# Second feed-forward block: how the last hidden pair's spill to DRAM is issued (queue and time of the store of `u`)

A Trainium2 kernel in Tile, reviewed for correctness before it was run.

## The reference

~~~python
import jax, jax.numpy as jnp
from jax import lax
import numpy as np
D_MODEL = 1024
BATCH = 1
SEQ = 512
DEPTH = 1
N_META = 16
D_FF = 2816
RET_HEADS = 4
RET_DK = 256
RET_DV = 512
RET_CHUNK = 128
ATT_HEADS = 8
ATT_DH = 128
IDX_HEADS = 8
IDX_DH = 64
TOPK_MAX = 256
DSA_QBLOCK = 32
ROPE_THETA = 10000.0
EPS = 1e-6
RET_QK = RET_HEADS * RET_DK
RET_V = RET_HEADS * RET_DV
ATT_W = ATT_HEADS * ATT_DH
IDX_Q = IDX_HEADS * IDX_DH
IN_SPLITS = (RET_QK, RET_QK, RET_V, RET_V, ATT_W, ATT_W, ATT_W, IDX_Q, IDX_DH, IDX_HEADS, D_MODEL, D_MODEL)
D_IN = sum(IN_SPLITS)
kernel_name = 'hybrid_retention_dsa_macaron'
def rmsnorm(x, g):
    xf = x.astype(jnp.float32)
    y = xf * lax.rsqrt(jnp.mean(xf * xf, axis=-1, keepdims=True) + EPS)
    return (y * g.astype(jnp.float32)).astype(x.dtype)
def rope(x, pos):
    d = x.shape[-1]
    inv_freq = ROPE_THETA ** (-jnp.arange(0, d, 2, dtype=jnp.float32) / d)
    ang = pos.astype(jnp.float32)[:, None] * inv_freq[None, :]
    cos = jnp.cos(ang)[:, None, :]
    sin = jnp.sin(ang)[:, None, :]
    xf = x.astype(jnp.float32)
    x1, x2 = xf[..., : d // 2], xf[..., d // 2:]
    return jnp.concatenate([x1 * cos - x2 * sin, x2 * cos + x1 * sin], axis=-1).astype(x.dtype)
def swiglu(u, w_gate, w_up, w_down):
    return (jax.nn.silu(u @ w_gate) * (u @ w_up)) @ w_down
def retention(q, k, v):
    out_dtype = v.dtype
    q, k, v = (a.astype(jnp.float32) for a in (q, k, v))
    B, H, T, _ = q.shape
    C = RET_CHUNK
    n = (T - N_META) // C
    log_g = jnp.log1p(-(2.0 ** (-5.0 - jnp.arange(H, dtype=jnp.float32))))
    def decay_matrix(c):
        i = jnp.arange(c, dtype=jnp.float32)
        diff = i[:, None] - i[None, :]
        return jnp.where(diff >= 0, jnp.exp(log_g[:, None, None] * jnp.maximum(diff, 0.0)), 0.0)
    qm, km, vm = q[:, :, :N_META], k[:, :, :N_META], v[:, :, :N_META]
    y_meta = jnp.einsum('bhqk,bhke->bhqe', jnp.einsum('bhqd,bhkd->bhqk', qm, km) * decay_matrix(N_META), vm)
    zeta_m = jnp.exp(log_g[:, None] * (N_META - 1.0 - jnp.arange(N_META, dtype=jnp.float32)))
    state0 = jnp.einsum('bhkd,bhke->bhde', km * zeta_m[..., None], vm)
    d_in = decay_matrix(C)
    pos_c = jnp.arange(C, dtype=jnp.float32)
    xi = jnp.exp(log_g[:, None] * (pos_c + 1.0))[..., None]
    zeta = jnp.exp(log_g[:, None] * (C - 1.0 - pos_c))[..., None]
    g_chunk = jnp.exp(log_g * C)[:, None, None]
    def to_chunks(a):
        return a[:, :, N_META:].reshape(B, H, n, C, a.shape[-1]).transpose(2, 0, 1, 3, 4)
    def step(state, qkv):
        qc, kc, vc = qkv
        inner = jnp.einsum('bhqk,bhke->bhqe', jnp.einsum('bhqd,bhkd->bhqk', qc, kc) * d_in, vc)
        cross = jnp.einsum('bhqd,bhde->bhqe', qc, state) * xi
        state = g_chunk * state + jnp.einsum('bhkd,bhke->bhde', kc * zeta, vc)
        return state, inner + cross
    _, y_chunks = lax.scan(step, state0, (to_chunks(q), to_chunks(k), to_chunks(v)))
    y_real = y_chunks.transpose(1, 2, 0, 3, 4).reshape(B, H, n * C, v.shape[-1])
    y = jnp.concatenate([y_meta, y_real], axis=2)
    y = y * lax.rsqrt(jnp.mean(y * y, axis=-1, keepdims=True) + EPS)
    return y.astype(out_dtype)
def dsa_attention(q, k, v, qi, ki, wi, k_top):
    B, T, H, dh = q.shape
    nb = -(-T // DSA_QBLOCK)
    t_pad = nb * DSA_QBLOCK
    pad = t_pad - T
    def blocks(a):
        a = jnp.pad(a, [(0, 0), (0, pad)] + [(0, 0)] * (a.ndim - 2))
        return a.reshape((B, nb, DSA_QBLOCK) + a.shape[2:]).swapaxes(0, 1)
    pos_blocks = jnp.arange(t_pad, dtype=jnp.int32).reshape(nb, DSA_QBLOCK)
    key_pos = jnp.arange(T, dtype=jnp.int32)
    meta_pos = jnp.arange(N_META, dtype=jnp.int32)
    k_meta, v_meta = k[:, :N_META], v[:, :N_META]
    scale = ATT_DH ** -0.5
    idx_scale = (IDX_DH ** -0.5) * (IDX_HEADS ** -0.5)
    gather = jax.vmap(lambda a, i: a[i])
    def one_block(args):
        qb, qib, wib, tq = args
        rel = jax.nn.relu(jnp.einsum('bqhd,bsd->bqhs', qib, ki))
        score = jnp.einsum('bqh,bqhs->bqs', wib, rel).astype(jnp.float32) * idx_scale
        admissible = (key_pos[None, :] >= N_META) & (key_pos[None, :] <= tq[:, None])
        score = jnp.where(admissible[None], score, -jnp.inf)
        _, sel = lax.top_k(score, k_top)
        sel_ok = (sel >= N_META) & (sel <= tq[None, :, None])
        k_sel = gather(k, sel)
        v_sel = gather(v, sel)
        s_meta = jnp.einsum('bqhd,bmhd->bhqm', qb, k_meta).astype(jnp.float32) * scale
        s_meta = jnp.where((meta_pos[None, :] <= tq[:, None])[None, None], s_meta, -jnp.inf)
        s_sel = jnp.einsum('bqhd,bqkhd->bhqk', qb, k_sel).astype(jnp.float32) * scale
        s_sel = jnp.where(sel_ok[:, None], s_sel, -jnp.inf)
        p = jax.nn.softmax(jnp.concatenate([s_meta, s_sel], axis=-1), axis=-1).astype(v.dtype)
        return (jnp.einsum('bhqm,bmhd->bqhd', p[..., :N_META], v_meta)
                + jnp.einsum('bhqk,bqkhd->bqhd', p[..., N_META:], v_sel))
    out = lax.map(one_block, (blocks(q), blocks(qi), blocks(wi), pos_blocks))
    return out.swapaxes(0, 1).reshape(B, t_pad, H, dh)[:, :T]
def hybrid_mixer(u, pos, k_top, w_in, w_ret_out, w_att_out, w_mix_out):
    B, T, _ = u.shape
    proj = u @ w_in
    offs = [int(o) for o in np.cumsum(IN_SPLITS)[:-1]]
    rq, rk, rv, rg, aq, ak, av, iq, ik, iw, g_ret, g_att = jnp.split(proj, offs, axis=-1)
    rq = rope(rq.reshape(B, T, RET_HEADS, RET_DK), pos)
    rk = rope(rk.reshape(B, T, RET_HEADS, RET_DK), pos) * (RET_DK ** -0.5)
    rv = rv.reshape(B, T, RET_HEADS, RET_DV)
    yr = retention(rq.transpose(0, 2, 1, 3), rk.transpose(0, 2, 1, 3), rv.transpose(0, 2, 1, 3))
    yr = yr.transpose(0, 2, 1, 3).reshape(B, T, RET_V)
    yr = (jax.nn.silu(rg) * yr) @ w_ret_out
    aq = rope(aq.reshape(B, T, ATT_HEADS, ATT_DH), pos)
    ak = rope(ak.reshape(B, T, ATT_HEADS, ATT_DH), pos)
    av = av.reshape(B, T, ATT_HEADS, ATT_DH)
    iq = rope(iq.reshape(B, T, IDX_HEADS, IDX_DH), pos)
    ik = rope(ik.reshape(B, T, 1, IDX_DH), pos)[:, :, 0]
    ya = dsa_attention(aq, ak, av, iq, ik, iw, k_top).reshape(B, T, ATT_W) @ w_att_out
    merged = jax.nn.sigmoid(g_ret) * yr + jax.nn.sigmoid(g_att) * ya
    return merged @ w_mix_out
def setup_inputs(seed: int = 0) -> dict:
    key = jax.random.key(seed)
    ks = jax.random.split(key, 16)
    f32 = jnp.float32
    def dense(k, fan_in, fan_out):
        return jax.random.normal(k, (DEPTH, fan_in, fan_out), f32) * fan_in ** -0.5
    def gain(k, shape):
        return 1.0 + 0.02 * jax.random.normal(k, shape, f32)
    return {
        'x': jax.random.normal(ks[0], (BATCH, SEQ, D_MODEL), f32),
        'meta_tokens': jax.random.normal(ks[1], (N_META, D_MODEL), f32),
        'ffn1_norm': gain(ks[2], (DEPTH, D_MODEL)),
        'ffn1_w_gate': dense(ks[3], D_MODEL, D_FF),
        'ffn1_w_up': dense(ks[4], D_MODEL, D_FF),
        'ffn1_w_down': dense(ks[5], D_FF, D_MODEL),
        'mix_norm': gain(ks[6], (DEPTH, D_MODEL)),
        'w_in': dense(ks[7], D_MODEL, D_IN),
        'w_ret_out': dense(ks[8], RET_V, D_MODEL),
        'w_att_out': dense(ks[9], ATT_W, D_MODEL),
        'w_mix_out': dense(ks[10], D_MODEL, D_MODEL),
        'ffn2_norm': gain(ks[11], (DEPTH, D_MODEL)),
        'ffn2_w_gate': dense(ks[12], D_MODEL, D_FF),
        'ffn2_w_up': dense(ks[13], D_MODEL, D_FF),
        'ffn2_w_down': dense(ks[14], D_FF, D_MODEL),
        'final_norm': gain(ks[15], (D_MODEL,)),
    }
def reference(x, meta_tokens, ffn1_norm, ffn1_w_gate, ffn1_w_up, ffn1_w_down, mix_norm, w_in, w_ret_out, w_att_out, w_mix_out, ffn2_norm, ffn2_w_gate, ffn2_w_up, ffn2_w_down, final_norm):
    B, L, D = x.shape
    k_top = min(TOPK_MAX, L // 4)
    meta = jnp.broadcast_to(meta_tokens.astype(x.dtype)[None], (B, N_META, D))
    h = jnp.concatenate([meta, x], axis=1)
    pos = jnp.arange(h.shape[1], dtype=jnp.int32)
    for l in range(DEPTH):
        h = h + 0.5 * swiglu(rmsnorm(h, ffn1_norm[l]), ffn1_w_gate[l], ffn1_w_up[l], ffn1_w_down[l])
        h = h + hybrid_mixer(rmsnorm(h, mix_norm[l]), pos, k_top, w_in[l], w_ret_out[l], w_att_out[l], w_mix_out[l])
        h = h + 0.5 * swiglu(rmsnorm(h, ffn2_norm[l]), ffn2_w_gate[l], ffn2_w_up[l], ffn2_w_down[l])
    y = rmsnorm(h, final_norm)
    return y[:, N_META:]
_drawn_inputs = setup_inputs
def setup_inputs(seed=0):
    import zlib
    import numpy as np
    out = dict(_drawn_inputs(seed))
    spreads = {}
    factors = {'ffn1_norm': 5.001, 'mix_norm': 3.563, 'ffn2_norm': 7.467, 'final_norm': 2.86}
    for name, (base, spread) in spreads.items():
        noise = np.random.default_rng([zlib.crc32(name.encode()), seed]).standard_normal(out[name].shape)
        drawn = base * np.exp(spread * noise) if base else spread * noise
        out[name] = __import__('jax').numpy.asarray(drawn.astype(out[name].dtype))
    for name, factor in factors.items():
        out[name] = (out[name] * factor).astype(out[name].dtype)
    return out
~~~

## The kernel before

This version passed the check below.

Parts that the change does not touch are left out, as marked.

~~~python
import math
from contextlib import ExitStack
import numpy as np
import concourse.bass as bass
import concourse.tile as tile
from concourse import mybir
from concourse.masks import make_identity
from concourse._compat import with_exitstack
F32 = mybir.dt.float32
F32R = mybir.dt.float32r
AF = mybir.ActivationFunctionType
ALU = mybir.AluOpType
PSUM = bass.MemoryType.PSUM
DRAM = bass.MemoryType.DRAM
P = 128
D = 1024
KD = D // P
S = 512
NM = 16
T = S + NM
TX = 576
WPAD = 64
TH = T // 2
XO = 48
FF = 2816
NF = FF // P
RH = 4
DK = 256
DV = 512
AH = 8
DH = 128
IH = 8
ID = 64
TOPK = 128
EPS = 1e-6
NEG = -1.0e30
MARK = -3.0e38
OFF_RQ, OFF_RK, OFF_RV, OFF_RG = 0, 1024, 2048, 4096
OFF_AQ, OFF_AK, OFF_AV = 6144, 7168, 8192
OFF_IQ, OFF_IK, OFF_GR, OFF_GA = 9216, 9728, 9800, 10824
KQ = [0, 112, 240, 256, 496]
UB = 240
UW = 768
def _constants():
    pos = np.arange(T, dtype=np.float32)
    rope = np.zeros((3, 2, P, T), np.float32)
    for i, d in enumerate((64, 128, 256)):
# ... lines 48 to 51 left out
        cos = np.tile(np.cos(ang), (reps, 1))
        sin = np.tile(np.sin(ang), (reps, 1))
# ... lines 54 to 68 left out
def kernel_body(ctx: ExitStack, tc: tile.TileContext, x, meta, g1, wg1, wu1, wd1, gm,
# ... lines 70 to 77 left out
    def pool(name, bufs=1, space=None, side=None):
# ... lines 79 to 81 left out
        return tc.tile_pool(name=name, bufs=bufs, reuse_waits="tile", **kw)
    cpool = ctx.enter_context(tc.tile_pool(name="cpool", bufs=1))
    xpool = ctx.enter_context(tc.tile_pool(name="xpool", bufs=1))
    wpool = ctx.enter_context(tc.tile_pool(name="wpool", bufs=2))
    dpool = ctx.enter_context(tc.tile_pool(name="dpool", bufs=1, space=DRAM))
    ident = cpool.tile([P, P], F32, name="ident")
    make_identity(nc, ident)
    ones = cpool.tile([P, 1], F32, name="ones")
    nc.gpsimd.memset(ones, 1.0)
    ones_r = cpool.tile([P, P], F32R, name="ones_r")
    nc.gpsimd.memset(ones_r.bitcast(F32), 1.0)
    mhalf = cpool.tile([P, 5], F32, name="mhalf")
    nc.gpsimd.memset(mhalf, -0.5)
    gains = cpool.tile([P, 3, KD], F32, name="gains")
# ... lines 96 to 103 left out
    def load_w(src, nk, n):
        raw = wpool.tile([P, 2048], F32, tag="raw", name="raw", bufs=2)
# ... lines 106 to 108 left out
    def split_w(v, eng=nc.vector):
        nk, n = v.shape[1], v.shape[2]
        hi = wpool.tile([P, 1024 + WPAD], F32R, tag="whi", name="whi", bufs=3)[:, w_at[0] :]
        lo = wpool.tile([P, 1024 + WPAD], F32R, tag="wlo", name="wlo", bufs=3)[:, w_at[0] :]
# ... lines 113 to 116 left out
    def mm3(outs, w, xs, nk, first=True, last=True, onto=False, between=()):
        wh, wl = w
        for k in range(nk):
# ... lines 120 to 122 left out
            xh, xl = xs(k)
            for i, (a, b) in enumerate(((wh, xh), (wh, xl), (wl, xh))):
                for o, sl in outs:
                    nc.tensor.matmul(o, a[:, k, :], b[:, sl], start=first and k == 0 and i == 0,
# ... lines 127 to 143 left out
    def new_x(k, at=0):
        h = xpool.tile([P, TX], F32R, tag=f"xh{k}", name=f"xh{k}")[:, at : at + T]
        l = xpool.tile([P, TX], F32R, tag=f"xl{k}", name=f"xl{k}")[:, at : at + T]
# ... lines 147 to 150 left out
    REAL = slice(NM, T)
    LATE = slice(NM + P, T)
    NL = S - P
# ... lines 154 to 157 left out
    def tmp():
        if tp.get("make"):
            return tp["make"]()
        return tp["pool"].tile([P, T], F32, tag="tmp", name="tmp", bufs=tp["bufs"])
    def rstd_steps(ssum, n, dim, dst, sp, psum):
        ends = [min(b * P, n - P) for b in range(-(-n // P))]
        nb = len(ends)
        col = psum()
        for b, t0 in enumerate(ends):
            nc.tensor.matmul(col[:, b : b + 1], ssum[:, t0 : t0 + P], ones, start=True, stop=True)
        yield from rstd_of(col, n, dim, dst, sp, psum, P - (n - S))
    def rstd_of(col, n, dim, dst, sp, psum, tail):
        nb = -(-n // P)
        ms = sp.tile([P, 5], F32, tag="ms", name="ms", bufs=2)
        nc.vector.tensor_scalar(ms[:, :nb], col[:, :nb], 1.0 / dim, EPS, ALU.mult, ALU.add)
        r = sp.tile([P, 5], F32, tag="rcol", name="rcol", bufs=2)
# ... lines 174 to 185 left out
        for c0 in range(0, n, S):
            cs = slice(c0, min(c0 + S, n))
            for i, part in enumerate((hi, lo)):
                nc.tensor.matmul(ps[:, cs], ones_r, part[:, cs], start=i == 0, stop=i == 1)
        nc.scalar.activation(dst, ps[:, :n], AF.Copy)
# ... lines 191 to 193 left out
    def add_square(h, ssum, first, tpool, n=T, bufs=2, eng=nc.gpsimd):
        if first:
            nc.scalar.activation(ssum[:, :n], h, AF.Square)
        else:
            sq = tpool.tile([P, wide(n)], F32, tag="sq", name="sq", bufs=bufs)
            nc.scalar.activation(sq[:, :n], h, AF.Square)
            eng.tensor_tensor(ssum[:, :n], ssum[:, :n], sq[:, :n], ALU.add)
    R = cpool.tile([P, T], F32, name="R", tag="R", bufs=2)
    late = {}
    ssum2 = cpool.tile([P, T], F32, name="ssum2", tag="ssum2")
    hd = dpool.tile([KD, P, S], F32, name="hd")
    vst = dpool.tile([6, P, 4, 4, P], F32, name="vst")
    vd = dpool.tile([6, 2, P, P], F32, name="vd")
    fq = dpool.tile([P, 4, S], F32, name="fq")
    fs = dpool.tile([P, 4, S], F32, name="fs")
    fk = dpool.tile([2, P, T], F32, name="fk")
    gd = dpool.tile([2 * KD, P, S], F32, name="gd")
    hx = dpool.tile([8, P, 9, S // 2], F32, name="hx")
    wx = dpool.tile([4, P, 9, S], F32, name="wx")
    hx1 = dpool.tile([8, P, 8, TH], F32, name="hx1")
    wx1 = dpool.tile([4, P, 8, S], F32, name="wx1")
    F0, F1 = 4, 20
    C1, C2 = slice(0, S), slice(S, D)
    wrows1, wrows = (w[F0 * P : f1 * P, :].rearrange("(k two p) c -> two p k c", two=2, p=P)
                     for w, f1 in ((wd1, F1), (wd2, NF)))
    BLOCK_SUMS = ((1, 2, 1, ALU.add), (2, 0, 2, ALU.subtract), (0, 1, 0, ALU.subtract), (3, 3, 0, ALU.subtract))
    BLOCKS = ((0, C1), (1, C2), (0, C2), (1, C1))
    def gap(p, n):
        nc.gpsimd.memset(p.tile([P, n], F32, tag=f"gap{n}", name="gap"), 0.0)
    gap(cpool, 8)
    xlast = cpool.tile([P, KD, 32], F32, name="xlast")
# ... lines 225 to 232 left out
    BUSY = {mybir.EngineType.PE, mybir.EngineType.Activation, mybir.EngineType.DVE}
    def steps_through(steps, ahead=None):
# ... lines 235 to 238 left out
        def upper(i):
            if i < len(steps):
# ... lines 241 to 246 left out
                hi, lo = (wpool.tile([P, 1024 + WPAD], F32R, tag=t, name=t, bufs=3)[:, at : at + n * c]
# ... lines 248 to 268 left out
    class Sevens:
        def __init__(self, n, width, wg, wu):
            self.n, self.th, self.width, self.wg, self.wu = n, n // 2, width, wg, wu
            self.one, self.two = slice(0, n // 2), slice(n // 2, n)
            self.hid, self.xn, self.ts, self.behind = {}, [], {}, []
        def wsum(self):
            return self.sums.tile([P, 4 * self.n], F32, tag="wsum", name="wsum", bufs=2)
        def room(self, name):
            return self.rooms.tile([P, 4, self.th], F32, tag=name, name=name, bufs=2)
        def token_sums(self, p):
            self.tt = [p.tile([P, 2, 4, self.width], F32R, tag=f"t{c}", name=f"t{c}") for c in "hl"]
        def bank(self, name):
            return self.banks.tile([P, S], F32, tag="bank", name=name)
# ... lines 282 to 288 left out
        def hidden(self, f, src, which=(0, 1)):
            hid = self.hid
            if f not in hid:
                h, l = (self.hidp.tile([P, 2, self.width], F32R, tag=f"h{c}{f // 2 % 3}", name=f"h{c}")[:, :, : self.n]
# ... lines 293 to 297 left out
        def spare(self, c, name):
            return self.hidp.tile([P, 2, self.width], F32, tag=f"h{c}2", name=name)[:, :, : self.n]
# ... lines 300 to 330 left out
        def catch_up(self):
            now, self.behind = self.behind, []
            for do in now:
                do()
        def seven(self, src_w, f, take, soon=False):
# ... lines 336 to 339 left out
            def copy(name, ps):
                d[name] = self.rooms.tile([P, th], F32, tag=name, name=name, bufs=2)
# ... lines 342 to 389 left out
        def pair_steps(self, f, soon):
            d, th = {}, self.th
            def take_gate(i, ps, other):
# ... lines 393 to 397 left out
                if i == 1:
                    self.behind.append(lambda: nc.scalar.activation(st[:, 0:2], g[:, 0:2], AF.Silu))
                elif i == 2:
                    self.behind.append(lambda: nc.scalar.activation(st[:, 2], ps[:, :th], AF.Silu))
                elif i == 3:
                    nc.scalar.activation(st[:, 3], g[:, 3], AF.Silu)
            def take_up(i, ps, other):
# ... lines 405 to 418 left out
                else:
# ... lines 420 to 423 left out
                    else:
                        self.behind.append(lambda: self.behind.append(self.hidden(f, tiles)))
            return self.seven(self.wg, f, take_gate) + self.seven(self.wu, f, take_up, soon)
    GAP1 = 152
    mixps, mx = ExitStack(), {}
    def sm_tile(name):
        return mx["sm"].tile([P, S], F32, tag="sm", name=name)
    def mm_tile(name):
        return mx["mm"].tile([P, 1024], F32, tag="mm", name=name)
# ... lines 433 to 435 left out
    if True:
# ... lines 437 to 442 left out
        def pair_tile(name):
            i = mm_count[0]
            mm_count[0] += 1
            return mm_pools[i % len(mm_pools)].tile([P, 1024], F32, tag="mm", name=name)
        def bank(name):
            return banks.tile([P, S], F32, tag="bank", name=name)
        grow = [st_pool.tile([KD * n, P], F32, tag=f"grow{n}", name="grow") for n in (1, 2)]
        nc.scalar.dma_start(grow[0], g1.rearrange("(k p) -> k p", p=P))
        for i, g in enumerate((gm, g2)):
            nc.gpsimd.dma_start(grow[1][i * KD : (i + 1) * KD, :], g.rearrange("(k p) -> k p", p=P))
        def gains_in(i, n):
# ... lines 454 to 456 left out
        hall = fp.tile([P, 4352], F32, tag="hT", name="hT")
# ... lines 458 to 461 left out
        idle = st_pool.tile([P, 512], F32R, tag="idle", name="idle")
        nc.vector.memset(idle.bitcast(F32), 1.0)
        half = (slice(0, D // 2), slice(D // 2, D))
        xt = [st_pool.tile([n, D], F32, tag=f"xt{b}", name=f"xt{b}") for b, (_, n) in enumerate(bounds)]
# ... lines 466 to 475 left out
        first_raw = [wpool.tile([P, 2048], F32, tag="raw", name="raw", bufs=2)[:, : KD * P]
# ... lines 477 to 489 left out
        def turned(h, ks):
            hs = (slice(0, CUT0), slice(CUT0, T))[h]
            w = hs.stop - hs.start
            ps = bank("pst")
            for i, k in enumerate(ks):
                for b, (t0, rows) in enumerate(sides[h]):
                    c = i * w + b * P
                    nc.tensor.transpose(ps[:, c : c + rows], xt[2 * h + b][:, k * P : (k + 1) * P], ident[:rows, :rows])
# ... lines 498 to 512 left out
        def new_w():
            return [wpool.tile([P, 1024 + WPAD], F32R, tag=n, name=n, bufs=3)[:, w_at[0] : w_at[0] + 1024]
# ... lines 515 to 528 left out
        sums = fp.tile([P, 5], F32, tag="sums", name="sums")
        nc.gpsimd.memset(sums, 1.0)
        junk = st_pool.tile([P, D], F32, tag="junk", name="junk")
# ... lines 532 to 699 left out
        def finish(c, half):
# ... lines 701 to 703 left out
            def upper():
# ... lines 705 to 708 left out
                if not begins:
                    d["sq"] = sqp[0].tile([P, wide(TH)], F32, tag="sq", name="sq", bufs=4)[:, :TH]
# ... lines 711 to 724 left out
        def one_row(tag):
            return cpool.tile([P, T], F32, tag=tag, name="hraw", bufs=2 if tag == "R" else 1)
        def spill1(f, u):
            k = (f - F0) // 2
            all4 = hidp.tile([P, 2, TX], F32, tag=turn(room_tags), name="ts")[:, :, :T].rearrange("p a (b t) -> p a b t", b=2)
# ... lines 730 to 747 left out
        def bring_first(k):
            t = hidp.tile([P, S], F32, tag="wq", name="wq")
# ... lines 750 to 764 left out
        def nothing(k):
            pass
        s1.spill = {f: (lambda u, f=f: s1.behind.append(lambda: spill1(f, u))) for f in range(F0, F1, 2)}
        s1.extra = [lambda k=k, do=do: do(k) for k in range(8) for do in (next_first, nothing, sums1, bring_next)][:31]
        unit, ahead, streams = {}, [4], {}
        def load_row(src, nk, n):
            v = unit["p"].tile([P, T], F32, tag="xr", name="raw", bufs=6)[:, : nk * n].rearrange("p (k c) -> p k c", k=nk)
            in_order(v, src.rearrange("(k p) c -> p k c", p=P))
            return v
        SPARE_W = {("Z", 2), ("U", 0), ("Y", 2), ("V", 0), ("W", 2), ("Q", 0)}
        FINISHED = {("U", 1): ((0, 0),), ("U", 2): ((1, 0),), ("Y", 0): ((2, 0),), ("Y", 1): ((3, 0),),
                    ("W", 0): ((4, 1),), ("W", 1): ((5, 1),), ("W", 2): ((6, 1),),
                    ("Q", 0): ((7, 1), (0, 1)), ("Q", 1): ((1, 1), (2, 1)), ("Q", 2): ((3, 1),)}
        def product1(tag, src, which, pool_of, taken, onto=None):
            steps, ws = [], []
            for j in range(4):
                d = {}
                def pre(j=j, d=d, ws=ws):
                    if j % 2 == 0:
                        t = unit["p"].tile([P, 2048], F32, tag="wr", name="raw", bufs=2) if (tag, j) in SPARE_W else \
                            wpool.tile([P, 2048], F32, tag="raw", name="raw", bufs=2)
# ... lines 786 to 789 left out
                    d["x"] = one_row(turn(raw_tags)) if first else unit["p"].tile([P, T], F32, tag="xr", name="raw", bufs=6)
                    in_order(d["x"].rearrange("p (k t) -> p k t", k=2), hx1[which, :, 2 * j : 2 * j + 2, :])
                def upper(d=d):
                    hi, lo = (wpool.tile([P, 1024 + WPAD], F32R, tag=t, name=t, bufs=3)[:, w_at[0] :][:, : 2 * S]
                              .rearrange("p (k c) -> p k c", k=2) for t in ("whi", "wlo"))
                    lower_w = in_two(d["w"], hi, lo)
                    xp = hidp.tile([P, 2, TX], F32R, tag=turn(part_tags), name="xp")[:, :, :T]
# ... lines 797 to 799 left out
                def run(w, lower, j=j, d=d):
                    if j == 0 and onto is None:
                        streams[tag] = [unit[pool_of].tile([P, S], F32, tag="bank", name=f"ps{tag}")[:, :TH] for _ in range(4)]
# ... lines 803 to 809 left out
                    for c in range(4):
                        for k in range(2):
                            for i, (a, m) in enumerate(((w[0], h), (w[0], l), (w[1], h))):
                                nc.tensor.matmul(pss[c], a[:, k, c * P : (c + 1) * P], m[:, k, :],
                                                 start=first and k == 0 and i == 0, stop=last and k == 1 and i == 2,
# ... lines 815 to 833 left out
        def begin_sums(c):
            if c == 0:
                late["R"] = cpool.tile([P, T], F32, name="R2", tag="R", bufs=2)
                late["s"] = cpool.tile([P, T], F32, name="ssum2", tag="ssum2")
# ... lines 838 to 846 left out
        steps = down(0, 4, keep_sums)
        for f in range(F0, NF, 2):
            steps += s1.pair_steps(f, False)
        n_busy = len(steps)
# ... lines 851 to 870 left out
        def room(name):
            return dv["pool"].tile([P, 1024], F32, tag="rm", name=name, bufs=4)
        def place(tag):
            return dv["pool"].tile([P, 4, S], F32, tag=tag, name=tag)
        def out_tile():
            return dv["pool"].tile([P, T], F32, tag="ev", name="ev", bufs=2)
# ... lines 877 to 969 left out
        def bring():
            hall_r = fp.tile([P, 4352], F32R, tag="hT", name="rqk")
# ... lines 972 to 999 left out
        class Values:
            PRODUCTS = [("11", "B11", "X"), ("12", "B21", "Z"), ("s2", "T2", "X"), ("s1", "T1", "Y"),
# ... lines 1002 to 1034 left out
            def last_tokens(self):
                ps = sm_tile("psvl")
                for i, qs in enumerate((("11", "12"), ("21", "22"))):
                    for k in range(KD):
                        for c in range(4):
# ... lines 1040 to 1050 left out
            def steps(self, nxt, beside):
# ... lines 1052 to 1054 left out
                def step(i):
# ... lines 1056 to 1060 left out
                    def run(w, lower):
# ... lines 1062 to 1067 left out
                        for t in range(2):
                            for k in range(2):
                                xh, xl = self.tokens(name, j + k, t)
                                for m, (a, b) in enumerate(((xh, w[0]), (xl, w[0]), (xh, w[1]))):
                                    nc.tensor.matmul(d[bank_][t], a, b[:, k, :], start=not onto and j + k + m == 0,
                                                     stop=j + k == 3 and m == 2, skip_group_check=onto)
# ... lines 1074 to 1167 left out
    def rope_tables(i, mp):
        c = mp.tile([P, T], F32, tag="cos", name="cos", bufs=1)
        s = mp.tile([P, T], F32, tag="sin", name="sin", bufs=1)
# ... lines 1171 to 1184 left out
    def index_steps():
# ... lines 1186 to 1190 left out
        for j in (3, 2, 1):
            n = P * (j + 1)
            for h0 in range(0, IH, 2):
                qh, ql = iqh[:, h0 // 2, :], iql[:, h0 // 2, :]
                qs = slice((j - 1) * P, j * P)
                pair = [sm_tile("pssc") for _ in range(2)]
                for i, (a, b) in enumerate(((qh, ikh), (qh, ikl), (ql, ikh))):
                    for ps, r in zip(pair, (0, 64)):
                        nc.tensor.matmul(ps[:, :n], a[r : r + 64, qs], b[r : r + 64, :n], start=i == 0, stop=i == 2)
                rels = [tmp() for _ in pair]
                for rel, ps in zip(rels, pair):
                    nc.scalar.activation(rel[:, :n], ps[:, :n], AF.Relu)
                for h, rel in enumerate(rels, h0):
                    nc.vector.scalar_tensor_tensor(
                        score[j], rel[:, :n], wt[:, j, h : h + 1],
                        caus[:, S - n :] if h == 0 else score[j], ALU.mult, ALU.add)
                yield
    def select_steps():
# ... lines 1209 to 1211 left out
        for j in (3, 2, 1):
            for _ in range(TOPK // 8):
                top = bp.tile([P, 8], F32, tag="top", name="top", bufs=2)
# ... lines 1215 to 1218 left out
    TR = 2 * 32 + NM
    def stacked(p, name, n):
        t = p.tile([P, n], F32R, tag=name, name=name)
# ... lines 1222 to 1247 left out
    def gate(cols, gp):
# ... lines 1249 to 1251 left out
        t = gp.tile([P, S], F32, tag="gate", name="gate", bufs=2)
# ... lines 1253 to 1263 left out
    def vraw():
        return vr["pool"].tile([P, 2048], F32, tag="vraw", name="vraw")
    if True:
        TT = nc.vector.tensor_tensor
        heads = [dict(t=[], sg=[], o=[]) for _ in range(RH)]
        def bring_index():
            new_decay(0)
            vr["parts"] = [rt.tile([P, 4, S], F32R, tag=f"vo{i}", name="vo") for i in range(2)]
# ... lines 1272 to 1274 left out
            for g in range(2):
                js = slice(2 * g, 2 * g + 2)
                nc.sync.dma_start(ia[g], fq[:, js, :NL])
                for r in range(4):
                    o = r ^ 1
                    nc.gpsimd.dma_start(ib[g][32 * r : 32 * r + 32], fq[32 * o : 32 * o + 32, js, :NL])
            for i, t in enumerate((cosi, sini)):
                nc.sync.dma_start(t, rope[0, i, :, REAL])
            nc.gpsimd.dma_start(ka[:64, :S], fs[:64, 0, :])
# ... lines 1284 to 1287 left out
            nc.sync.dma_start(caus, causal)
            for i, t in enumerate((cos, sin)):
                nc.sync.dma_start(t, rope[2, i])
        def index_turned(g):
# ... lines 1292 to 1308 left out
        def new_decay(h):
            u = heads[h]["u"] = rt.tile([P, UW], F32, tag="u", name="u")
# ... lines 1311 to 1345 left out
        def decayed(h):
# ... lines 1347 to 1349 left out
            for kb in range(5):
# ... lines 1351 to 1354 left out
                for k in range(2):
                    for i, (a, b) in enumerate(((rk[k][0], rq[k][0]), (rk[k][0], rq[k][1]), (rk[k][1], rq[k][0]))):
                        nc.tensor.matmul(ps[:kn, :n], a[:, ks], b[:, KQ[kb] :],
                                         start=k == 0 and i == 0, stop=k == 1 and i == 2)
# ... lines 1359 to 1362 left out
                if kb < 4:
                    ph = rt.tile([P, wide(n)], F32R, tag=f"ph{kb}", name="ph")[:, :n]
                    pl = rt.tile([P, wide(n)], F32R, tag=f"pl{kb}", name="pl")[:, :n]
# ... lines 1366 to 1370 left out
        def weighted(ps, vb, prob):
            for kb in range(4):
                vh, vl = (part[:, kb * P : (kb + 1) * P] for part in vb[:2])
                ph, pl = prob[kb]
                for i, (a, b) in enumerate(((vh, ph), (vh, pl), (vl, ph))):
                    nc.tensor.matmul(ps[:, KQ[kb] :], a, b, start=kb == 0 and i == 0, stop=False)
            nc.tensor.matmul(ps[:, KQ[4] :], vb[2], tp["p"][:TR, :NM], start=False, stop=True)
        def weigh(h, c):
# ... lines 1379 to 1381 left out
            if c == 0:
                three = rt.tile([P, 3, S], F32, tag="three", name="three")
                d["ssum"], d["sq"], d["rn"] = (three[:, i, :] for i in range(3))
            if c % 2 == 0:
                d["to"] = rt.tile([P, 2, S], F32, tag="to", name="to", bufs=2)
# ... lines 1387 to 1393 left out
        def silu(h, ps):
            sg = rt.tile([P, S], F32, tag="sg", name="sg", bufs=4)
            nc.scalar.activation(sg, ps, AF.Silu)
            heads[h]["sg"].append(sg)
        def norm_sums(h):
# ... lines 1399 to 1402 left out
            ms = rt.tile([P, 5], F32, tag="ms", name="ms", bufs=2)
            nc.vector.tensor_scalar(ms[:, :4], col[:, :4], 1.0 / DV, EPS, ALU.mult, ALU.add)
            r = d["rcol"] = rt.tile([P, 5], F32, tag="rcol", name="rcol", bufs=2)
# ... lines 1406 to 1413 left out
        def norm_all(h):
            d = heads[h]
            ps = sm_tile("psn")
            for i, part in enumerate(d["diag"]):
                nc.tensor.matmul(ps, ones_r, part, start=i == 0, stop=i == 1)
            if h:
# ... lines 1420 to 1445 left out
        def pair():
            next(picks["pairs"], None)
        def proj(name, sl, between, behind):
            def run(w, lower):
                if sl is None:
# ... lines 1451 to 1455 left out
                lower()
                behind(ps)
            return run
        def steps_of(tiles_, runs, *how):
            return [(*t, r, 0, *how) for t, r in zip(tiles_, runs)]
        THREE = ((2, pair), (4, pair), (7, pair))
# ... lines 1462 to 1544 left out
        def outputs(h, beside):
            def step(i):
                def run(w, lower):
                    if h == 0 and i == 0:
                        ixs.close()
                        ap = accs.enter_context(pool("acc", 1, side="right"))
                        acc_r.extend(ap.tile([P, S], F32, tag=f"accr{c}", name=f"accr{c}") for c in range(KD))
# ... lines 1552 to 1559 left out
                    rounds = [(j, 0, 4) for j in range(2)] if i else [(j, k, k + 2) for k in (0, 2) for j in range(2)]
                    for n, (j, k0, k1) in enumerate(rounds):
                        ps = pss[j]
                        mm3([(ps, slice(0, S))], [t[:, k0:k1, j * P : (j + 1) * P] for t in w],
# ... lines 1564 to 1590 left out
        def attention_tables():
            hall_a = fp.tile([P, 4352], F32R, tag="hT", name="akq")
            for j, later in enumerate(("", "later ")):
                att[later + "k"] = [hall_a[:, (2 * j + i) * TX :][:, :T] for i in range(2)]
                att[later + "q"] = [hall_a[:, 4 * TX + (2 * j + i) * S :][:, :S] for i in range(2)]
            for i, t in enumerate(("cos", "sin")):
                att[t] = rtab.tile([P, T], F32, tag=t, name=t)
# ... lines 1598 to 1601 left out
        def keep_gate(ps):
            t = rt.tile([P, S], F32, tag="sg", name="gate", bufs=4)
# ... lines 1604 to 1630 left out
        def beside_last(i):
# ... lines 1632 to 1636 left out
            if i == 2:
                for c, t in enumerate(last_gates, 2):
                    TT(acc_r[c], acc_r[c], t, ALU.mult)
            pick(2)
# ... lines 1641 to 1651 left out
        bias = [bp.tile([P, NM + P * (j + 1)], F32, tag=f"bias{j}", name=f"bias{j}") for j in range(4)]
        score = [None] + [bp.tile([P, P * (j + 1)], F32, tag=f"score{j}", name=f"score{j}") for j in range(1, 4)]
        caus = bp.tile([P, S], F32, tag="caus", name="caus")
# ... lines 1655 to 1659 left out
        cosi, sini = (ix.tile([P, S], F32, tag=t, name=t) for t in ("cos", "sin"))
        iw = ix.tile([IH, S], F32, tag="iw", name="iw")
        ikh = ix.tile([P, S], F32R, tag="ikh", name="ikh")
        ikl = ix.tile([P, S], F32R, tag="ikl", name="ikl")
        iqh, iql = (ix.tile([P, 4, NL], F32R, tag=f"iq{c}", name=f"iq{c}") for c in "hl")
        cos, sin = (rtab.tile([P, T], F32, tag=t, name=t) for t in ("cos", "sin"))
        gap(rtab, 32)
        wt = bp.tile([P, 4, IH], F32, tag="wt", name="wt")
# ... lines 1668 to 1672 left out
        ixs_at = [rt.tile([P, 2, S], F32, tag="to", name="ixs", bufs=2).rearrange("p a t -> p (a t)") for _ in range(2)]
        three = rt.tile([P, 3, S], F32, tag="three", name="ixs").rearrange("p a t -> p (a t)")
# ... lines 1675 to 1688 left out
    def gate_a(ps):
        mm3([(ps, REAL)], ga.next(), xs, KD)
        t = tp["pool"].tile([P, S], F32, tag="gate", name="gate", bufs=2)
# ... lines 1692 to 1694 left out
    def block_room(tag):
        if tag == "R":
            return cpool.tile([P, T], F32, tag="R", name="wq", bufs=2)[:, :S]
        if tag == "ssum2":
            return cpool.tile([P, T], F32, tag="ssum2", name="wq")[:, :S]
        return bp.tile([P, S], F32, tag=tag, name="wq")
# ... lines 1701 to 1706 left out
    def block_sums(k, *ts):
        for i, (to, x, y, op) in enumerate(BLOCK_SUMS):
            tc.keep_in_program_order(nc.vector.tensor_tensor(ts[to], ts[x], ts[y], op))
            nc.sync.dma_start(wx[i, :, k, :], ts[to])
# ... lines 1711 to 1717 left out
    with pool("ao") as ao:
        vo = [ao.tile([P, AH, S], F32R, tag=f"vo{i}", name="vo") for i in range(2)]
        ao_parts = [(vo[0][:, c, :], vo[1][:, c, :]) for c in range(AH)]
        with pool("at") as at:
# ... lines 1722 to 1725 left out
            for j in range(4):
                wj = min(P * (j + 2), T)
                pj = at.tile([P, wj], F32, tag=f"pj{j}", name=f"pj{j}")
# ... lines 1729 to 1754 left out
            def scores(q, k):
                for j in (2, 1, 0, 3):
# ... lines 1757 to 1762 left out
                    else:
                        outs, sv = halves(mm_tile("psS3"))
                    for i, (a, b) in enumerate(((q[0], k[0]), (q[0], k[1]), (q[1], k[0]))):
                        for o_, sl in outs:
                            nc.tensor.matmul(o_, a[:, qs], b[:, sl], start=i == 0, stop=i == 2)
                    s = tmp()
                    m = at.tile([P, 4], F32, tag="stat", name="stat", bufs=8)
# ... lines 1770 to 1776 left out
            def transpose_p():
                parts = []
                for kb in range(4):
# ... lines 1780 to 1785 left out
                    ph = at.tile([P, wide(n)], F32R, tag=f"pth{kb}", name="pth")[:, :n]
                    pl = at.tile([P, wide(n)], F32R, tag=f"ptl{kb}", name="ptl")[:, :n]
# ... lines 1788 to 1803 left out
            with tc.manual_schedule(engines=BUSY):
                w = gr.next()
                t, t5 = (at.tile([P, S], F32, tag="gate", name="gate", bufs=2) for _ in range(2))
# ... lines 1807 to 1845 left out
        with pool("ou") as ou:
            tp.update(pool=ou, bufs=3)
            sa = []
            for c in range(2):
                t = ou.tile([P, S], F32, tag="gate", name="gate", bufs=1)
# ... lines 1851 to 1856 left out
            for c in range(KD):
# ... lines 1858 to 1863 left out
                if c < n_left:
                    t = ou.tile([P, S], F32, tag="sa", name="sa", bufs=3)
# ... lines 1866 to 1873 left out
                mh = mgp.tile([P, S], F32R, tag=f"mh{c}", name="mh")
                ml = mgp.tile([P, S], F32R, tag=f"ml{c}", name="ml")
# ... lines 1876 to 1888 left out
    hTok = [hpool.tile([P, D], F32, tag=f"hTok{b}", name=f"hTok{b}") for b in range(4)]
    ssum3 = hpool.tile([P, S], F32, tag="ssum3", name="ssum3")
    R3 = hpool.tile([P, S], F32, tag="R3", name="R3")
    s2 = Sevens(S, S, wg2, wu2)
    s2.sums = ctx.enter_context(pool("sums2", 1))
    with pool("om") as ou:
# ... lines 1895 to 1903 left out
        for c in range(KD):
            hc = ou.tile([P, S], F32, tag="hc", name="hc", bufs=4)
# ... lines 1906 to 1921 left out
        RS = slice(0, S)
# ... lines 1923 to 1938 left out
    R = R3
    mixps.close()
    with pool("hid2") as hidp, ExitStack() as later:
# ... lines 1942 to 1981 left out
        def products(ps, b, k, w, j, first, last, onto=False):
            h, l = s2.hid[k]
            bs = slice(b * P, (b + 1) * P)
            for i, (a, m) in enumerate(((h, w[0]), (h, w[1]), (l, w[0]))):
                nc.tensor.matmul(ps, a[:, bs], m[:, j, :], start=first and i == 0, stop=last and i == 2,
                                 skip_group_check=onto)
        def down(f0, nf, n, taken_by):
            d = {}
            steps = []
            for at in range(n):
                c, k0 = divmod(at * 2, nf)
                def pre(at=at, c=c, k0=k0):
                    if at % 2 == 0:
                        d["raw"] = wpool.tile([P, 2048], F32, tag="raw", name="raw", bufs=2).rearrange("p (k c) -> p k c", k=4)
# ... lines 1996 to 2010 left out
                            taken_by(b, c)
                    s2.next_sum4()
                steps.append((pre, lambda at=at: d[at], run))
            return steps, d
        def keep(b, c):
            pass
        fin = {}
        def square_sum(b, i, cs):
            junk = fin["p"].tile([P, 512], F32, tag="junk", name="junk", bufs=2)
            nc.scalar.activation(junk[:, : cs.stop - cs.start], hTok[b][:, cs], AF.Square,
                                 accum_out=fin["sums"][:, b, i : i + 1])
        def mean(b, i, last):
            at = fin["sums"][:, b, i : i + 1]
            nc.vector.tensor_scalar(at, at, 1.0 / D, fin["sums"][:, b, i - 1 : i] if i else EPS, ALU.mult, ALU.add)
            if last:
                r = fin["p"].tile([P, 1], F32, tag="fr", name="fr", bufs=4)
                nc.gpsimd.tensor_tensor(r, at, mhalf[:, 0:1], ALU.pow)
                return r
        def gain(b, cs):
            h = hTok[b][:, cs]
            nc.vector.tensor_tensor(h, h, fin["gfb"][:, cs], ALU.mult)
        def finish(b, i, cs, last=False):
            square_sum(b, i, cs)
            gain(b, cs)
            return mean(b, i, last)
        def leave(b, r):
            rows = slice(b * P, (b + 1) * P)
            nc.vector.tensor_scalar(hTok[b][:, :512], hTok[b][:, :512], r, None, ALU.mult)
            nc.sync.dma_start(out[rows, :512], hTok[b][:, :512])
            nc.scalar.activation(hTok[b][:, 512:], hTok[b][:, 512:], AF.Copy, scale=r)
            nc.scalar.dma_start(out[rows, 512:], hTok[b][:, 512:])
        room_tags, part_tags, raw_tags = ["hh2", "hl2"], ["hh0", "hl0", "hh2", "hl2"], [0, 1, 0, 2]
        def turn(tags):
            tags.append(tags.pop(0))
            return tags[-1]
        def spill(f, u):
            k = (f - F0) // 2
            ts = hidp.tile([P, 2, S], F32, tag=turn(room_tags), name="ts").rearrange("p a (b t) -> p (a b) t", b=2)
            for i, (a, b) in enumerate(((u[:, 1], u[:, 0]), (u[:, 3], ts[:, 0]), (u[:, 3], u[:, 1]), (u[:, 2], ts[:, 1]))):
                nc.gpsimd.tensor_tensor(ts[:, i], a, b, ALU.subtract)
            for i, t in enumerate((u, ts)):
                nc.gpsimd.dma_start(hx[4 * i : 4 * i + 4, :, k, :].rearrange("o p t -> p o t"), t)
        s2.spill = {f: (lambda u, f=f: spill(f, u)) for f in range(F0, NF, 2)}
        def part_raw():
            i = turn(raw_tags)
            if i == 0:
                return cpool.tile([P, T], F32, tag="R", name="hraw", bufs=2)[:, :S]
            if i == 1:
                return cpool.tile([P, T], F32, tag="ssum2", name="hraw")[:, :S]
            return hpool.tile([P, S], F32, tag="ssum3", name="hraw")
        streams, ahead, behind = {}, [4], []
        def product(tag, src, which, taken, onto=None):
            steps, ws = [], []
            for j in range(5):
                d = {"nk": 2 if j < 4 else 1}
                def pre(j=j, d=d, ws=ws):
                    late, nk = ahead[0] > 4, d["nk"]
                    ks = slice(2 * j, 2 * j + nk)
                    if j == 4:
                        ws.append(fin["p"].tile([P, S], F32, tag="wr1", name="raw", bufs=2).rearrange("p (k c) -> p k c", k=1))
                    elif j % 2 == 0:
                        t = fin["p"].tile([P, 2048], F32, tag="wr", name="raw", bufs=4) if late else \
                            wpool.tile([P, 2048], F32, tag="raw", name="raw", bufs=2)
                        ws.append(t.rearrange("p (k c) -> p k c", k=4))
                    d["w"] = ws[j // 2][:, j % 2 * 2 : j % 2 * 2 + nk]
                    nc.sync.dma_start(d["w"], src[:, ks, :])
                    x_at = fin["p"].tile([P, S], F32, tag="xr", name="hraw", bufs=8) if late else part_raw()
                    d["x"] = x_at[:, : nk * 2 * P]
                    nc.sync.dma_start(d["x"].rearrange("p (k t) -> p k t", k=nk), hx[which, :, ks, :])
                def upper(d=d):
                    nk = d["nk"]
                    hi, lo = (wpool.tile([P, 1024 + WPAD], F32R, tag=t, name=t, bufs=3)[:, w_at[0] :][:, : nk * S]
                              .rearrange("p (k c) -> p k c", k=nk) for t in ("whi", "wlo"))
                    lower_w = in_two(d["w"], hi, lo)
                    xp = hidp.tile([P, 2, S], F32R, tag=turn(part_tags), name="xp")[:, :, : nk * 2 * P]
                    lower_x = in_two(d["x"], xp[:, 0], xp[:, 1])
                    d["xp"] = xp.rearrange("p a (k t) -> p a k t", k=nk)
                    return hi, lo, lambda: (lower_w(), lower_x())
                def run(w, lower, j=j, d=d):
                    if j == 0 and onto is None:
                        streams[tag] = [s2.bank(f"ps{tag}") for _ in range(2)]
                    pss = streams[onto or tag]
                    for b in range(2):
                        half_product(pss[b], d, w, b, j == 0 and onto is None, j == 4, onto is not None)
                        if b == 0:
                            lower()
                            s2.catch_up()
                            if behind:
                                behind.pop(0)()
                    if j == 4:
                        taken(pss)
                steps.append((pre, upper, run, d))
            return steps
        def half_product(ps, d, w, b, first, last, onto, cs=slice(0, S)):
            h, l = (d["xp"][:, i, :, b * P : (b + 1) * P] for i in range(2))
            nk = d["nk"]
            for k in range(nk):
                for i, (a, m) in enumerate(((h, w[0]), (h, w[1]), (l, w[0]))):
                    nc.tensor.matmul(ps[:, cs], a[:, k, :], m[:, k, cs], start=first and k == 0 and i == 0,
                                     stop=last and k == nk - 1 and i == 2, skip_group_check=onto)
# ... lines 2111 to 2116 left out
        def finished(half, i, cs, last=False):
            rs = {}
            for b in (2 * half, 2 * half + 1):
                behind.append(lambda b=b: rs.update({b: finish(b, i, cs, last)}))
            if last:
                for b in (2 * half, 2 * half + 1):
                    behind.append(lambda b=b: leave(b, rs[b]))
        def lower_left_done(pss):
            added((1, C1))(pss)
# ... lines 2126 to 2132 left out
        steps = down(0, 4, 4, keep)[0]
        for f in range(F0, NF, 2):
            steps += s2.pair_steps(f, False)
        n_busy = len(steps)
# ... lines 2137 to 2146 left out
        with tc.manual_schedule(engines=BUSY):
# ... lines 2148 to 2176 left out
            gfb = fin["gfb"] = fp.tile([P, D], F32, tag="gfb", name="gfb")
            nc.sync.dma_start(gfb, gf.partition_broadcast(P))
            fin["sums"] = fp.tile([P, 4, 4], F32, tag="sums", name="sums")
            ahead[0] = 8
            for _ in pipe:
                pass
            assert not behind
            pss = streams["Q"]
            quarters = (slice(0, 256), slice(256, 512))
# ... lines 2186 to 2195 left out
            for cs, at in zip(quarters, ats):
                add_sums(1, at, pss[1][:, cs])
            for i, at in enumerate(ats):
                square_sum(1, 1 + i, at)
            leave(0, r0)
# ... lines 2201 to 2212 left out
_INS = ["x", "meta_tokens", "ffn1_norm", "ffn1_w_gate", "ffn1_w_up", "ffn1_w_down", "mix_norm", "w_in",
        "w_ret_out", "w_att_out", "w_mix_out", "ffn2_norm", "ffn2_w_gate", "ffn2_w_up", "ffn2_w_down",
        "final_norm"]
_OUTS = [((1, 512, 1024), "float32")]
def kernel(**inputs):
# ... lines 2218 to 2223 left out
    for name, a in given.items():
        arrays[f"in_{name}_dram"] = a
        args.append(nc.dram_tensor(f"in_{name}_dram", a.shape, mybir.dt.from_np(a.dtype), kind="ExternalInput").ap())
    for i, (shape, dtype) in enumerate(_OUTS):
        dt = mybir.dt.from_np(np.dtype(dtype))
        args.append(nc.dram_tensor(f"out_{i}_dram", shape, dt, kind="ExternalOutput").ap())
# ... lines 2230 to 2234 left out
~~~

## The change

For the last pair of hidden blocks, the store of the four quarter tiles `u` leaves the GpSimd queue, where it stood behind four subtractions and software descriptor generation. It goes to the Activation queue's hardware path instead. The store is put in `s2.behind`, so ScalarE reaches it at the next `catch_up` and does not stall on the vector work that has just been issued. The sums `ts` and all earlier pairs still go through GpSimd. The first down-projection product that needs the last slice of `hx` should then start sooner.

~~~diff
--- before.py
+++ after.py
@@ -2047,10 +2047,14 @@
             k = (f - F0) // 2
             ts = hidp.tile([P, 2, S], F32, tag=turn(room_tags), name="ts").rearrange("p a (b t) -> p (a b) t", b=2)
             for i, (a, b) in enumerate(((u[:, 1], u[:, 0]), (u[:, 3], ts[:, 0]), (u[:, 3], u[:, 1]), (u[:, 2], ts[:, 1]))):
                 nc.gpsimd.tensor_tensor(ts[:, i], a, b, ALU.subtract)
-            for i, t in enumerate((u, ts)):
-                nc.gpsimd.dma_start(hx[4 * i : 4 * i + 4, :, k, :].rearrange("o p t -> p o t"), t)
+            tos = [hx[4 * i : 4 * i + 4, :, k, :].rearrange("o p t -> p o t") for i in range(2)]
+            if f == NF - 2:
+                s2.behind.append(lambda: nc.scalar.dma_start(tos[0], u))
+            else:
+                nc.gpsimd.dma_start(tos[0], u)
+            nc.gpsimd.dma_start(tos[1], ts)
         s2.spill = {f: (lambda u, f=f: spill(f, u)) for f in range(F0, NF, 2)}
         def part_raw():
             i = turn(raw_tags)
             if i == 0:
~~~

## The check

The check is the build for the chip, then a run in the instruction-level simulator with its race detector on. The run must end, and the outputs must be finite and agree with the reference within bounds. The ways it can end:

A. it passes
B. a data race: two accesses to the same memory (SBUF, PSUM or DRAM) that nothing orders, a PSUM bank conflict among them
C. a semaphore race: a wait that different increments can meet, or an increment or clear that is not ordered with a wait and can change what the wait sees
D. deadlock or hang: instructions wait on each other for ever, whether the build finds the cycle, the simulator stops, or the run times out
E. NaN or inf turns up in an output or on the way
F. wrong values: finite, but they differ from the reference by more than the check allows
G. a read of memory that was never written or still holds another tile's data, or an access out of bounds
H. the build refuses the kernel: no space, an operand or instruction that the hardware rules do not allow, or a check of the builder such as low-precision accumulation
I. the chip stops the program with an error

## The review, before the run

**Indices and closure.** `F0 = 4` and `NF = 22`, so the pairs are f = 4, 6, …, 20 and `f == NF - 2` holds once, at k = 8. This is the last of the nine slices in `hx` ([8, P, 9, 256]). `tos[0]` is `hx[0:4, :, 8, :]` and `tos[1]` is `hx[4:8, :, 8, :]`, the same regions as before. The lambda captures `tos` and `u` from its own call of `spill`, and only one call makes it, so late binding does no harm. All nine slices of both halves are still written once.

**Operand rules.** By `room`, `u` is an F32 tile [P, 4, 256], and `hx` is F32. The transfer neither casts, accumulates nor transposes. The Trainium skill's DMA page ties only cast and accumulate to GpSimd, so the Activation queue may issue it. It has 128 × 4 contiguous runs of 1 KiB, far below the descriptor limit. `leave` already issues scalar DMAs in the same region.

**Readers and writers of `u`.** The DMA and the four GpSimd subtractions only read `u`, so their mutual order does not matter. `ts` is still stored from GpSimd after the subtractions. No later pair asks for the tag of `u`, so its two slots do not rotate onto it.

**Order against the reads of `hx`.** Tile orders accesses as they are traced, so the store must be traced before the load that reads slice 8. That load is in `pre` for j == 4, with `ks = slice(8, 9)`. The first product's j == 4 is step `n_busy + 4`. Its `pre` always takes a tile from `fin["p"]`. The first four `part_raw` loads, those of j = 0..3, take R twice, ssum2 and ssum3. Those loads touch only k = 0..7. So the first read of slice 8 is traced after the `fin` pool opens, near `ahead[0] = 8`.

**The deferral, the place that deserves the least trust.** `catch_up` swaps the list first: `now, self.behind = self.behind, []`. An entry added while it runs therefore waits for the following call.
- If `spill` is called straight from the last pair step, the store is traced at the next `catch_up`. That is either a drain before `fin` opens or the middle of step `n_busy`.
- If the last take is itself deferred, the store slips by one more call.

One thing must come after the store: the `pre` of j == 4. If the store came after that `pre`, the load would read unwritten DRAM for `which` in 0..3.

The lines that drain and switch pools are not shown. The non-spill branch, `self.behind.append(lambda: self.behind.append(self.hidden(f, tiles)))`, already needs two further calls with tiles derived from the same rooms. The scheme is therefore built to drain deferred work over more than one call. `product.run` also calls `s2.catch_up()` in every step, so the store cannot be lost.

**Deadlock.** PE, ACT and DVE keep program order. The store waits on ScalarE for the DVE writes of `u`, which are earlier in that order. ScalarE work near it splits slices j ≤ 3, which do not depend on slice 8. Loads into reused space may wait for the store, but it does not wait for them. No cycle appears.

**Races and semaphores.** The SBUF tile and the DRAM tile `hx` are both tracked by Tile, which makes the waits across the Activation and SP queues. No hand-written semaphore is involved. The PSUM code is untouched.

**Numerics.** The same bytes are stored, so values can change only through a wrong order.

The change is sound if the drain comes before the pool switch, and the existing two-stage deferrals make that likely.

Chances: A 62%, B 6%, C 2%, D 6%, E 3%, F 2%, G 11%, H 7%, I 1%.

Forecast: A.

## The result

The version produced NaN or inf.

~~~text
NonfiniteError: hx_89 has 32768 nan elements, 100%
~~~

## The repair

A later version passed the same check. Against the failing version:

~~~diff
--- before.py
+++ after.py
@@ -2043,22 +2043,19 @@
         def turn(tags):
             tags.append(tags.pop(0))
             return tags[-1]
         def spill(f, u):
             k = (f - F0) // 2
             ts = hidp.tile([P, 2, S], F32, tag=turn(room_tags), name="ts").rearrange("p a (b t) -> p (a b) t", b=2)
             for i, (a, b) in enumerate(((u[:, 1], u[:, 0]), (u[:, 3], ts[:, 0]), (u[:, 3], u[:, 1]), (u[:, 2], ts[:, 1]))):
                 nc.gpsimd.tensor_tensor(ts[:, i], a, b, ALU.subtract)
             tos = [hx[4 * i : 4 * i + 4, :, k, :].rearrange("o p t -> p o t") for i in range(2)]
-            if f == NF - 2:
-                s2.behind.append(lambda: nc.scalar.dma_start(tos[0], u))
-            else:
-                nc.gpsimd.dma_start(tos[0], u)
+            (nc.sync if f == NF - 2 else nc.gpsimd).dma_start(tos[0], u)
             nc.gpsimd.dma_start(tos[1], ts)
         s2.spill = {f: (lambda u, f=f: spill(f, u)) for f in range(F0, NF, 2)}
         def part_raw():
             i = turn(raw_tags)
             if i == 0:
                 return cpool.tile([P, T], F32, tag="R", name="hraw", bufs=2)[:, :S]
             if i == 1:
                 return cpool.tile([P, T], F32, tag="ssum2", name="hraw")[:, :S]
             return hpool.tile([P, S], F32, tag="ssum3", name="hraw")
~~~

## Why

**What the number says.** The message counts 32768 elements of `hx`, all NaN. One slice `hx[which, :, 8, :]` is 128 × 256 = 32768 elements. A load for j < 4 takes two slices, 65536 elements, and either store of `spill` covers four planes, 131072. Of the accesses to `hx` that are printed, only the last load of a product fits: in `pre`, j == 4 has `nk` = 1 and reads `hx[which, :, ks, :]` with `ks = slice(8, 9)`.

In the printed code, slice 8 is written only by `spill` for f = 20, since k = (20 − 4) // 2 = 8. It is also the only slice whose store of `u` the change touched.

**The order of events.** Tile derives dependencies from the order in which accesses are traced. `s2.behind.append(lambda: nc.scalar.dma_start(tos[0], u))` traces nothing when `spill` runs. The store enters the program only when a `catch_up` calls the lambda.

Loads move the other way, since `pre` is traced several steps ahead of its `run`, by `ahead = [4]` and later `ahead[0] = 8`. Suppose the first product follows directly after the `n_busy` pair and down steps. Its j == 4 step is then `n_busy + 4`, and a lookahead of 4 or 8 traces that load no later than about the start of step `n_busy`.

The `catch_up` inside `product.run` comes only after the first `half_product` of that step. If the store waited for that call or a later one, the code order is: load of slice 8, then store of slice 8.

The load then has no earlier writer to wait for. The store gets a write-after-read dependency on the load, which is the order reversed. The simulator fills unwritten memory with NaN, so the whole slice reads as NaN, and the finite check reports it.

**The repair.** The cure is that `(nc.sync if f == NF - 2 else nc.gpsimd).dma_start(tos[0], u)` is called inside `spill`. The store is traced there, ahead of the load, and the load gets a true read-after-write wait. The version before the change also traced its store inside `spill` and passed. Both passing versions share that property and the failing one lacks it. This removes the fault and does not merely silence the check.

The queue is a separate matter. Sync in place of scalar keeps the store off GpSimd and away from ScalarE's program order, which was the purpose of the deferral. An immediate `nc.scalar.dma_start` should also restore the order (not run). The list `tos` and the GpSimd store of `ts` have no part in the fault.

**Not settled.** The lines that step the pipeline, and those that call `spill`, are left out above. So the exact call that traced the store, and which `which` in 0..3 was read first, cannot be fixed. The element count and the two passing versions do not depend on either.

## On a chip

The fault would do harm on a chip: the load would fetch whatever bytes the DRAM tile held, since the generated waits make the store follow the load, and the down-projection would use them. This rests on the code and on dependencies following trace order. What HBM would hold there is not shown, so the result could be finite but wrong, without any error.

## The review in hindsight

The review named the right place and the right mechanism: "If the store came after that `pre`, the load would read unwritten DRAM for `which` in 0..3." It then chose A, and put the largest share of the failure's weight on G (11 of 38 points, against 3 on E), although never-written memory reads as NaN here and can surface as E.

The step that went wrong is the pair of bounds. It allowed the store to be traced in "the middle of step `n_busy`", and it numbered the load's j == 4 step `n_busy + 4`, with the read traced "near `ahead[0] = 8`". It did not subtract that lookahead and set the two points side by side: with 4 or 8, that `pre` falls at or before the start of step `n_busy`, ahead of the `catch_up` in the middle of `run`. By its own numbers, one of its two drain places was already too late.

It closed the doubt with "so the store cannot be lost". Loss was not the danger; lateness was. The comparison with the deferred `self.hidden(f, tiles)` also assumed a like deadline. Nothing checked that `hidden`'s consumer is traced as early as a prefetch load.

## What to carry to other kernels

When a DRAM store is moved into a deferred list, compare the point where it is now traced with the point where the first load of those bytes is traced. Subtract the prefetch distance from the consumer's step before comparing. A dependency tracker that follows trace order gives no error for a load traced first; it makes the store wait for the load. When a store is to leave a slow queue, check whether the queue alone can change while the call stays where it was, as in the passing repair, and whether the new queue can carry the transfer (cast and accumulate need GpSimd).
